# A change to a kernel

A Trainium2 kernel in Tile. Each change is traced through the code before it is run; then its result is given, and at the end why.

## The inputs

From the reference program:

~~~python
D_MODEL = 1024
BATCH = 1
SEQ = 512
DEPTH = 1
DEC_BATCH = 8
DEC_SEQ = 8
PAST_LEN = 4096
PAGE_SIZE = 128
N_MEM = 256
CONV_WIDTH = 3
D_CONV = D_MODEL
RWKV_HEAD = 64
RWKV_HEADS = D_MODEL // RWKV_HEAD
D_RWKV = RWKV_HEADS * RWKV_HEAD
DECAY_LORA = 64
ICL_LORA = 64
MEM_HEADS = 4
MEM_HEAD_DIM = D_MODEL // MEM_HEADS
D_MEM = MEM_HEADS * MEM_HEAD_DIM
N_BRANCH = 3
D_SHIFT = 3 * D_RWKV + DECAY_LORA + ICL_LORA
D_IN = 4 * D_CONV + D_SHIFT + D_RWKV + 2 * D_MEM + N_BRANCH * D_MODEL
NORM_EPS = 1e-6
GN_EPS = RWKV_HEAD * 1e-5
kernel_name = 'hybrid_shortconv_rwkv7_memxattn_step'
_first_inputs = setup_inputs
_narrow_inputs = setup_inputs
~~~

The reference program's inputs, by name, type and shape:

~~~text
x_prompt: float32 [1, 512, 1024]
x_sample: float32 [8, 8, 1024]
mem_prompt: float32 [1, 256, 1024]
cache_mem_k: float32 [1, 8, 256, 4, 256]
cache_mem_v: float32 [1, 8, 256, 4, 256]
state_conv: float32 [1, 8, 2, 1024]
state_shift: float32 [1, 8, 3200]
state_wkv: float32 [1, 8, 16, 64, 64]
norm_in: float32 [1, 1024]
w_in: float32 [1, 1024, 13440]
conv_w: float32 [1, 3, 1024]
conv_b: float32 [1, 1024]
shift_mu: float32 [1, 3200]
decay_w0: float32 [1, 1024]
decay_up: float32 [1, 64, 1024]
icl_a0: float32 [1, 1024]
icl_up: float32 [1, 64, 1024]
k_k: float32 [1, 1024]
k_a: float32 [1, 1024]
r_k: float32 [1, 16, 64]
ln_x_g: float32 [1, 1024]
ln_x_b: float32 [1, 1024]
norm_mem: float32 [1, 1024]
w_mem_kv: float32 [1, 1024, 2048]
w_branch: float32 [1, 3, 1024, 1024]
w_out: float32 [1, 1024, 1024]
norm_final: float32 [1024]
~~~

## The kernel

This version passes the check below. Parts that the changes do not touch are left out, as marked.

~~~python
from contextlib import ExitStack
import numpy as np
import concourse.bass as bass
import concourse.tile as tile
from concourse import mybir
from concourse._compat import with_exitstack
F32 = mybir.dt.float32
F32R = mybir.dt.float32r
AF = mybir.ActivationFunctionType
ALU = mybir.AluOpType
AX = mybir.AxisListType
PSUM = bass.MemoryType.PSUM
DRAM = bass.MemoryType.DRAM
TICK = [0]
KBUF = (7, 9)
KB = 2
WARM = 12
XS = (2, 3, 5, 6)
AH = 3
LK = 1
XL2 = 4
MLAG = 51
XLAG = 19
CB = 2
MANUAL = {mybir.EngineType.PE}
T = 576
HT = 288
CD = float(np.exp(-0.5))
PCOL = {}
# ... lines 30 to 35 left out
NPAR = _n
CCOL = {}
# ... lines 38 to 41 left out
NCONST = _n
WH, WB, WC, WG, WP, WGR, WQ, WGM, WM = 0, 8, 16, 24, 32, 57, 65, 73, (81, 89, 97)
def v3(t):
    return t.rearrange("p (h t) -> p h t", h=2)
def pr(t):
    return v3(t)[:, :, 0:256]
def sm(t):
    return v3(t)[:, :, 256:288]
def cs(c):
    return slice(c * 64, c * 64 + 64)
def c9(t):
    return t.rearrange("p (c t) -> p c t", t=64)
def f2(t, c):
    return t[:, c].rearrange("p n t -> p (n t)")
PARTS = ((slice(0, 256), 256), (slice(256, 576), 320))
@with_exitstack
def hybrid_step(ctx, tc, x_nat, x_t, mem_t, w_in, w_br, w_mk, w_mv, w_o, kc, vc, swkv,
# ... lines 59 to 61 left out
    V, S, G, TE, DMA = (nc.vector, nc.scalar, nc.gpsimd, nc.tensor, nc.sync)
    def tt(e, out, a, b, op):
        e.tensor_tensor(out=out, in0=a, in1=b, op=op)
    def stt(out, a, s, b, op0, op1):
        V.scalar_tensor_tensor(out=out, in0=a, scalar=s, in1=b, op0=op0, op1=op1)
    def act(out, in_, f=AF.Copy, **k):
        S.activation(out, in_, f, **k)
    ctx.enter_context(tc.manual_schedule(engines=MANUAL))
    cst = ctx.enter_context(tc.tile_pool(name="cst", bufs=1))
    wp = ctx.enter_context(tc.tile_pool(name="wp", bufs=2))
    keep = ctx.enter_context(tc.tile_pool(name="keep", bufs=1))
    drp = ctx.enter_context(tc.tile_pool(name="drp", bufs=2, space=DRAM))
    pm = ctx.enter_context(tc.tile_pool(name="pm", bufs=2, space=PSUM))
    psd = ctx.enter_context(tc.tile_pool(name="psd", bufs=2, space=PSUM))
    pch = ctx.enter_context(tc.tile_pool(name="pch", bufs=1, space=PSUM))
    NC1 = CCOL["init"][0]
    idt = cst.tile([128, 128], F32, name="idt")
    NX = NC1 - 128
    con = cst.tile([128, NX + 200 + 128 + T // 2], F32, name="con", tag="cx")
    par = cst.tile([128, NPAR], F32, name="par")
    DMA.dma_start(out=par, in_=par_d)
    def cc(n):
        a, b = CCOL[n]
        return con[:, a - 128:b - 128]
    def pc(n, j):
        a = PCOL[n][0] + j
        return par[:, a:a + 1]
    def pcs(n):
        a, b = PCOL[n]
        return par[:, a:b]
# ... lines 92 to 94 left out
    nhalf = cst.tile([128, 16], F32, name="nhalf")
# ... lines 96 to 100 left out
    omm = cst.tile([128, 25], F32, name="omm")
    V.tensor_scalar(omm, pcs("mu"), -1.0, 1.0, op0=ALU.mult, op1=ALU.add)
    w0h = cst.tile([128, 16], F32, name="w0h")
    a, b = PCOL["w0"][0], PCOL["a0"][1]
    V.tensor_scalar(w0h, par[:, a:b], 0.5, None, op0=ALU.mult)
    kah = cst.tile([128, 16], F32, name="kah")
    V.tensor_scalar(kah[:, 0:8], pcs("k_a"), 0.5, None, op0=ALU.mult)
    V.tensor_scalar(kah[:, 8:16], pcs("k_a"), -0.5, 1.0, op0=ALU.mult, op1=ALU.add)
    cvo = cst.tile([128, 8, 18], F32, name="cvo")
    sho = cst.tile([128, 25, 9], F32, name="sho")
    xh = keep.tile([128, 8, T], F32R, name="xh", tag="s1")
    xl = keep.tile([128, 8, T], F32R, name="xl", tag="s2")
    def inv_rms(tr, ntok, half, pool, ones, lags, out):
        nt = (ntok + 127) // 128
        sq = pool.tile([128, ntok], F32, name="sq")
        for k in range(8):
            t = pool.tile([128, ntok], F32, name="xn", bufs=2)
            act(sq if k == 0 else t, tr[k], AF.Square)
            if k:
                tt(V, sq, sq, t, ALU.add)
        yield lags[0]
        z = psd.tile([128, 512], F32, name="s")
        ss = pool.tile([128, nt], F32, name="ss")
        rs = pool.tile([128, nt], F32, name="rs%d" % nt)
        for i in range(nt):
            n = min(128, ntok - i * 128)
            TE.matmul(z[0:n, i:i + 1], sq[:, i * 128:i * 128 + n], ones[:, 0:1], start=True, stop=True)
        nf = ntok // 128
        for q in (slice(0, nf), slice(nf, nt))[:1 + (nt > nf)]:
            n = 128 if q.start == 0 else ntok - nf * 128
            V.tensor_scalar(ss[0:n, q], z[0:n, q], 1.0 / 1024, 1e-6, op0=ALU.mult, op1=ALU.add)
            tt(G, rs[0:n, q], ss[0:n, q], nhalf[0:n, q], ALU.pow)
        dgs = []
        for i in range(nt):
            n = min(128, ntok - i * 128)
            dg = pool.tile([128, 128], F32, name="dg%d" % i)
            V.tensor_scalar(dg[0:n], ident[0:n], rs[0:n, i:i + 1], None, op0=ALU.mult)
            dgs.append(dg)
        yield lags[1]
        bc = [pch.tile([128, 512], F32, name=n) for n in "co"[:ntok // half]]
        for i in range(nt):
            n = min(128, ntok - i * 128)
            t0 = i * 128
            while t0 < i * 128 + n:
                h = t0 // half
                t1 = min(i * 128 + n, (h + 1) * half)
                TE.matmul(bc[h][:, t0 - h * half:t1 - h * half], ones[0:n],
                          dgs[i][0:n, t0 - i * 128:t1 - i * 128], start=True, stop=True)
                t0 = t1
        out += [rs, bc]
    lw = [cst.tile([128, 1024], F32R, name="lw%d" % i) for i in range(2)]
    up, dn = slice(0, 64), slice(64, 128)
    def stacks(out, a, b):
        act(out[0][up], a[up])
        act(out[1][dn], a[dn])
        act(out[0][dn], b[dn])
        act(out[1][up], b[up])
    def lora_weights(pool):
        for i in range(2):
            cols = slice(512 * i, 512 * i + 512)
            a, b = (pool.tile([128, 512], F32, name="lt", bufs=4) for _ in range(2))
            DMA.dma_start(out=a, in_=lora_d[:, cols])
            DMA.dma_start(out=b[up], in_=lora_d[dn, cols])
            DMA.dma_start(out=b[dn], in_=lora_d[up, cols])
            stacks([w[:, cols] for w in lw], a, b)
            for o, q in ((0, dn), (1, up)):
                tt(V, lw[o][q, cols], b[q], lw[o][q, cols].bitcast(F32), ALU.subtract)
    lo_eng = [G]
    nload = [0]
    def wload(src, pool=wp, bufs=(3, 3)):
        out = []
        for i in range(2):
            w = pool.tile([128, 512], F32, name="w", bufs=bufs[0])
            DMA.dma_start(out=w, in_=src[:, i * 512:i * 512 + 512])
            h = pool.tile([128, 512], F32R, name="wh", bufs=bufs[1])
            l = pool.tile([128, 512], F32R, name="wl", bufs=bufs[1])
            act(h, w)
            tt(lo_eng[nload[0] % len(lo_eng)], l, w, h.bitcast(F32), ALU.subtract)
            nload[0] += 1
            out.append((h, l))
        return out
    def mm(src, rh=None, rl=None, n=HT, ps=None, parts=None):
        rh, rl = (xh, xl) if rh is None else (rh, rl)
        if parts is None:
            parts = wload(src.rearrange("p k f -> p (k f)"))
        nh = 1 if n == 256 else 2
        if ps is None:
            ps = pm.tile([128, 2, 512], F32, name="m")
        for k in range(8):
            h, l = parts[k // 4]
            f = slice(k % 4 * 128, k % 4 * 128 + 128)
            for i, (a, b) in enumerate(((h, rh), (h, rl), (l, rh))):
                for hf in range(nh):
                    TE.matmul(ps[:, hf, :n], a[:, f], b[:, k, hf * n:hf * n + n],
                              start=(k == 0 and i == 0), stop=(k == 7 and i == 2))
                if nh == 2 or i:
                    yield
        return ps
    def m3(ps):
        return ps[:, :, 0:HT]
    class Lane:
        def __init__(self):
            self.q, self.cur, self.wait = [], None, 0
        def busy(self):
            return self.cur is not None or bool(self.q)
        def step(self):
            if self.wait > 0:
                self.wait -= 1
                return
            if self.cur is None:
                if not self.q:
                    return
                self.cur = self.q.pop(0)
            try:
                self.wait = next(self.cur) or 0
            except StopIteration:
                self.cur, self.wait = None, 0
    chain_lane, post_lane, prep_lane, inv_lane, mrg_lane = (Lane() for _ in range(5))
    lanes = [chain_lane, post_lane, mrg_lane, inv_lane, prep_lane]
    def drive(main):
        for _ in main:
            TICK[0] += 1
            for ln in lanes:
                ln.step()
    SLOTS = ("s3", "s3c", "s3d", "s3b")
    with tc.tile_pool(name="xi", bufs=1) as xi:
        mtr = xi.tile([128, 8, 256], F32, name="mtr")
        trs = [keep.tile([128, 2, T], F32, name="tr", tag=t) for t in SLOTS]
        tr = [trs[k // 2][:, k % 2, :] for k in range(8)]
        ones = xi.tile([128, 128], F32, name="ones")
        V.memset(ones, 1.0)
        mh = xi.tile([128, 8, 256], F32R, name="mh")
        ml = xi.tile([128, 8, 256], F32R, name="ml")
        def mem():
            for k in range(8):
                g = pc("norm_mem", k)
                act(mh[:, k, :], mtr[:, k, :], scale=g)
                stt(ml[:, k, :], mtr[:, k, :], g, mh[:, k, :].bitcast(F32), ALU.mult, ALU.subtract)
        mrs, xrs = [], []
        kst = keep.tile([128, 8, 256], F32, name="kst", tag="s4")
        bcs = xi.tile([128, 256], F32, name="bcs")
        def mem_rms():
            yield from inv_rms([mtr[:, k, :] for k in range(8)], 256, 256, xi, ones, (MLAG, 8), mrs)
            act(bcs, mrs[1][0][:, 0:256])
        def norm_x():
            yield from inv_rms(tr, T, HT, xi, ones, (XLAG, XL2), xrs)
            for k in range(8):
                xn = xi.tile([128, T], F32, name="xn", bufs=2)
                for h in range(2):
                    stt(v3(xn)[:, h], v3(tr[k])[:, h], pc("norm_in", k), xrs[1][h][:, 0:HT], ALU.mult, ALU.mult)
                act(xh[:, k, :], xn)
                tt(V, xl[:, k, :], xn, xh[:, k, :].bitcast(F32), ALU.subtract)
        def kout(j, ps):
            while not mrs:
                yield 0
            tt(V, kst[:, j, :], ps[:, j % 2, 0:256], bcs, ALU.mult)
            if j % 4 == 3:
                S.dma_start(out=o_mk[j - 3:j + 1].rearrange("j p m -> p j m"), in_=kst[:, j - 3:j + 1, :])
        def ahead(n):
            if n < 8:
                nxt.append(wload(w_mk[n].rearrange("p k f -> p (k f)"), xi, KBUF))
            elif n < 16:
                nxt.append(wload(w_mv[n - 8], xi, KBUF))
        nxt = []
        def load_x(j):
            for i in range(4):
                if XS[i] == j:
                    DMA.dma_start(out=trs[i], in_=x_t[:, 2 * i:2 * i + 2])
                    if i == 3:
                        prep_lane.q.append(norm_x())
        def kv():
            z = psd.tile([128, 512], F32, name="s")
# ... lines 273 to 283 left out
            for j in range(8):
                if j % 2 == 0:
                    ps = pm.tile([128, 2, 512], F32, name="m")
# ... lines 287 to 290 left out
            pv = [pm.tile([128, 2, 512], F32, name="m") for _ in range(2)]
# ... lines 292 to 308 left out
            for t in range(2):
                st = xi.tile([128, 1024], F32, name="vst")
# ... lines 311 to 317 left out
    def slots(tag, n):
        t = keep.tile([128, n, T], F32, name="t" + tag, tag=tag)
        return [t[:, j, :] for j in range(n)]
    yc = sum((slots(t, 2) for t in SLOTS[:3]), [])
    orw = slots("s4", 7)
    el = ctx.enter_context(tc.tile_pool(name="el", bufs=1, reuse_waits="tile"))
    def etile(tag, dt=F32, **k):
        return el.tile([128, T], dt, name="e" + tag, tag=tag, **k)
    EARLY = [(i, j) for i in (2, 1) for j in range(8)]
    gates = {}
    QT = ("r", "k", "A", "B", "C", "D", "E1", "F")
    qt = []
    def queries():
        for j in range(8):
            ps = yield from mm(w_in[WQ + j])
            t = etile(QT[j])
            act(v3(t), m3(ps), scale=1.0 / 16)
            qt.append(t)
            yield "tile"
    with ExitStack() as rctx:
        shf = rctx.enter_context(tc.tile_pool(name="shf", bufs=1, reuse_waits="tile"))
        rw = rctx.enter_context(tc.tile_pool(name="rw", bufs=2, reuse_waits="tile"))
        cvp = rctx.enter_context(tc.tile_pool(name="cvp", bufs=1, reuse_waits="tile"))
        def shift(ps, idx, out, flat=True):
            E = shf.tile([128, 513 + 72], F32, name="E", tag="E")
# ... lines 343 to 365 left out
        def conv(j):
            U = cvp.tile([128, 514 + 80], F32, name="U")
# ... lines 368 to 371 left out
            c = cvp.tile([128, T], F32, name="c")
# ... lines 373 to 386 left out
            def up(i):
                return U[:, i:i + 512].rearrange("p (h t) -> p h t", h=2)
            def us(i, hf):
                return Us[:, 4 * hf:4 * hf + 4, i:i + 8]
            def ys(hf):
                return v3(y)[:, hf, 256:288].rearrange("p (b t) -> p b t", t=8)
            cb = pc("conv_b", j)
# ... lines 394 to 405 left out
            th = cvp.tile([128, T], F32, name="c")
# ... lines 407 to 410 left out
        def early_gates():
            for i, j in EARLY:
                ps = yield from mm(w_in[WM[i] + j])
                t = cvp.tile([128, T], F32, name="c")
                act(v3(t), m3(ps), AF.Tanh, scale=0.5)
                d = gates[i, j] = drp.tile([128, T], F32, name="gate%d%d" % (i, j), bufs=1)
                S.dma_start(out=d, in_=t)
                yield "tile"
        lxt = keep.tile([128, 2, T], F32R, name="lx", tag="s3b")
        lx = [lxt[:, i, :] for i in range(2)]
        xlo = [keep.tile([128, T], F32R, name="xlo", tag="s4b"),
               rw.tile([128, T], F32R, name="xlo1", bufs=1)]
        blkr = rw.tile([128, 128], F32R, name="blkr", bufs=1)
        def lora():
            act(blkr, cc("blk"))
            ps = yield from mm(w_in[WP + 24])
            lor, swp = etile("A"), etile("B")
            shift(ps, 24, lor)
            act(lor[up], lor[up], AF.Tanh)
            S.dma_start(out=swp[dn], in_=lor[up])
            S.dma_start(out=swp[up], in_=lor[dn])
            stacks(lx, lor, swp)
            for o, (a, b) in enumerate(((lor, swp), (swp, lor))):
                tt(V, xlo[o][up], a[up], lx[o][up].bitcast(F32), ALU.subtract)
                tt(V, xlo[o][dn], b[dn], lx[o][dn].bitcast(F32), ALU.subtract)
        sb = rw.tile([128, 2, 128], F32, name="sb", bufs=1)
        G.memset(sb, 0.0)
        zini = rw.tile([108, 352], F32, name="zini", bufs=1)
        S.dma_start(out=zini, in_=const_d[0:108, NC1:NC1 + 352])
        osb = []
        for i in range(2):
            t = rw.tile([128, 5, 2, 64], F32, name="osb%d" % i, bufs=1)
# ... lines 443 to 445 left out
        def stile():
            return psd.tile([128, 512], F32, name="s")
# ... lines 448 to 452 left out
        HOPU = 7
        HOP = 7
        READY = 92
        def proj(p, i):
            ps = yield from mm(w_in[WP + 8 * i + p])
            if i < 2:
                t = etile("rk"[i])
                shift(ps, 8 * i + p, t)
            else:
                t = fvas[p]
                shift(ps, 8 * i + p, t[:, :, 0, :], flat=False)
            got[p, i] = t
        got, fvas = {}, {}
        def prep(p):
            r, k = got[p, 0], got[p, 1]
            fs = slice(p * 128, p * 128 + 128)
            A = etile("A")
            B = etile("B")
            C = etile("C")
            D = etile("D")
            E1 = etile("E1")
            F = etile("F")
            R = etile("R")
# ... lines 476 to 499 left out
            rn = rw.tile([128, 9, 2], F32, name="rn", bufs=3)
# ... lines 501 to 509 left out
            fkb = rw.tile([128, 9, 2, 64], F32, name="fkb", bufs=2)
            fva = fvas[p] = rw.tile([128, 9, 3, 64], F32, name="fva", bufs=2)
# ... lines 512 to 516 left out
            pcl = rw.tile([128, 16], F32, name="pcl")
# ... lines 518 to 520 left out
            def ar(c):
                return fva[:, c, 1:3, :].rearrange("p n t -> p (n t)")
            msk = rw.tile([128, 2, 9, 128], F32, name="msk")
# ... lines 524 to 545 left out
            scr = drp.tile([36, 32, 32], F32, name="scr")
            sco = drp.tile([36, 33, 32], F32, name="sco")
# ... lines 548 to 554 left out
            nin = rw.tile([108, 32, 32], F32, name="nin", bufs=1)
# ... lines 556 to 562 left out
            eh, el_ = etile("R", F32R), etile("A", F32R)
# ... lines 564 to 579 left out
        def invert(p, msk, mu_, nin, sco, fkb, fva, pcl, rn):
            yield 28
            zp = pch.tile([128, 512], F32, name="c")
            Z = zp[0:108, 0:352].rearrange("p (m k) -> p m k", k=32)
            tmp = rw.tile([108, 11 * 32], F32, name="tmp", bufs=1)
# ... lines 585 to 602 left out
        def merge(p, msk, fkb, fva, pcl, rn, ready):
# ... lines 604 to 606 left out
            def move(g):
# ... lines 608 to 610 left out
                t = rw.tile([128, 4, 128], F32, name="chk%d" % g, bufs=1)
# ... lines 612 to 618 left out
                t = rw.tile([128, 4, 128], F32, name="vu%d" % g, bufs=1)
# ... lines 620 to 622 left out
            def chunk_rows(out, z, cl):
                act(out[0:64], z[0:64])
                n = cl.stop - cl.start
                tt(V, out[64:128].rearrange("p c (h t) -> p c h t", h=2),
                   z[64:128].rearrange("p c (h t) -> p c h t", h=2),
                   rn[64:128, cl, :].unsqueeze(3).to_broadcast([64, n, 2, 64]), ALU.mult)
            def wy(cl):
# ... lines 630 to 632 left out
                def heads(z, h):
                    return z[hr[h], 0:64 * n].rearrange("p (c t) -> p c t", c=n)
# ... lines 635 to 639 left out
                yt = el.tile([128, n, 128], F32, name="yt", tag="v", bufs=2)
# ... lines 641 to 658 left out
            rws = rw.tile([128, 2, 64], F32, name="rws", bufs=1)
# ... lines 660 to 664 left out
            t1 = el.tile([128, 16, 32], F32, name="t1", tag="v", bufs=2)
# ... lines 666 to 668 left out
            z = stile()
            def group(u):
                q, n = 32 * (u % 4), 32 * (u // 4)
                return z[q:q + 32, n:n + 32]
# ... lines 673 to 698 left out
            t = rw.tile([128, 2, 128], F32, name="chs", bufs=1)
# ... lines 700 to 709 left out
        def chain(p, msk, fva, chk, vu, ys, rws, pcl):
            zsb = rw.tile([128, 2, 64], F32, name="zsb", bufs=1)
            def sample_s0():
                z = stile()
                z3 = z[:, 0:128].rearrange("p (n t) -> p n t", n=2)
                for b in range(8):
                    for h in range(2):
                        rows = slice(64 * h, 64 * h + 64)
                        TE.matmul(z3[rows, :, 8 * b:8 * b + 8], S0[rows, cs(b)], rws[rows, :, 8 * b:8 * b + 8],
                                  start=True, stop=True)
                act(zsb, z3)
            ob = osb[p % 2]
            for c in range(9):
                while ys[c] is None:
                    yield 0
                if c == 4:
                    while snew[0] < p:
                        yield 0
                    S0 = rw.tile([128, 512], F32, name="S0", bufs=1)
# ... lines 729 to 736 left out
                if c == g0:
                    po = pch.tile([128, 512], F32, name="o")
# ... lines 739 to 754 left out
                if c < 8:
                    ps = po[:, 256 + (c - g0) * 128:384 + (c - g0) * 128]
                    TE.matmul(ps, chk[c], vu[c], start=(c == 0), stop=(c % 2 == 1), skip_group_check=True)
                    for h in range(2):
# ... lines 759 to 761 left out
                        if c:
                            stt(d, b, pcl[rows, c:c + 1], d, ALU.mult, ALU.add)
                        else:
                            V.tensor_scalar(d, b, pcl[rows, c:c + 1], None, op0=ALU.mult)
                if last:
                    for q in range(n):
# ... lines 768 to 770 left out
            for h in range(2):
                rows = slice(64 * h, 64 * h + 64)
                S.dma_start(out=o_wp[p, rows, :], in_=sb[rows, 0, h * 64:h * 64 + 64])
            done[0] = p + 1
            post_lane.q.append(post(p, S0, vu[8], chk[8], pcl))
        def post(p, S0, vu8, chk8, pcl):
            ms = [rw.tile([128, 8, 64], F32, name="mb", tag="mb", bufs=1),
                  el.tile([128, 8, 64], F32, name="mb1", tag="v", bufs=2)]
# ... lines 779 to 782 left out
            for h in range(2):
                TE.matmul(z[64 * h:64 * h + 64], chk8[:, h * 64:h * 64 + 64], ms[h].rearrange("p b v -> p (b v)"),
                          start=True, stop=True)
            tt(V, S0, z, S0, ALU.add)
            snew[0] = p + 1
            tt(G, S0.rearrange("p (b v) -> p b v", b=8), S0.rearrange("p (b v) -> p b v", b=8),
# ... lines 789 to 792 left out
            st = rw.tile([128, 3, 10], F32, name="st", bufs=1)
            V.tensor_reduce(st[:, 0, :], of, axis=AX.X, op=ALU.add)
            V.tensor_scalar(st[:, 0, :], st[:, 0, :], 1.0 / 64, None, op0=ALU.mult)
            tt(G, of, of, st[:, 0, :].unsqueeze(2).to_broadcast([128, 10, 64]), ALU.subtract)
            yield 1
            sq = rw.tile([128, 10, 64], F32, name="sq", tag="mb", bufs=1)
            act(sq, of, AF.Square)
            V.tensor_reduce(st[:, 1, :], sq, axis=AX.X, op=ALU.add)
            G.tensor_scalar(st[:, 1, :], st[:, 1, :], 1.0 / 64, 64e-5, op0=ALU.mult, op1=ALU.add)
            tt(G, st[:, 2, :], st[:, 1, :], nhalf[:, 0:10], ALU.pow)
            yield 12
# ... lines 804 to 809 left out
            gn = shf.tile([128, T], F32, name="gn", tag="E")
            act(pr(gn), z.rearrange("p (h t) -> p h t", h=2), AF.Identity, scale=pc("ln_g", p), bias=pc("ln_b", p))
            z = stile()
            TE.transpose(z[:, 0:128], sq2[:, 4, :], ident)
            act(sm(gn), z[:, 0:64].rearrange("p (h t) -> p h t", h=2), AF.Identity, scale=pc("ln_g", p), bias=pc("ln_b", p))
            tt(G, orw[p], orw[p], gn, ALU.add)
        def rwkv_main():
            yield from lora()
            n = [0, 0]
            def filler():
                es = early_gates()
                def one():
                    for x in es:
                        yield x
                        if x == "tile":
                            return
                    yield
                    yield "tile"
                for j in range(8):
                    while j >= 6 and want[0] < 8:
                        yield from one()
                    yield from conv(j)
# ... lines 832 to 834 left out
            cg = filler()
            more = True
            while True:
                p = n[0] // 2
                if n[1] in fvas:
                    yield from proj(n[1], 2)
                    n[1] += 1
                elif p < 8 and want[0] >= p:
                    yield from proj(p, n[0] % 2)
                    n[0] += 1
                    if n[0] % 2 == 0:
                        prep_lane.q.append(prep(p))
                elif more:
                    more = False
                    for x in cg:
                        if x == "tile":
                            more = True
                            break
                        yield
                elif any(ln.busy() for ln in lanes) or n[1] < 8:
                    yield
                else:
                    return
        drive(rwkv_main())
    S.dma_start(out=o_conv, in_=cvo)
    S.dma_start(out=o_shift, in_=sho)
    late = ctx.enter_context(tc.tile_pool(name="late", bufs=1, reuse_waits="tile"))
    acc = late.tile([128, 8, T], F32, name="acc")
    def split(ys):
        yh = late.tile([128, 8, T], F32R, name="yh", tag="yh")
        yl = late.tile([128, 8, T], F32R, name="yl", tag="yl")
        for k in range(8):
            act(yh[:, k, :], ys[k])
            tt(V, yl[:, k, :], ys[k], yh[:, k, :].bitcast(F32), ALU.subtract)
        return yh, yl
    def branch(i, yh, yl, first=False, merged=None):
        for j in range(8):
            if (i, j) in gates:
                th = etile("v", bufs=2)
                DMA.dma_start(out=th, in_=gates[i, j])
            else:
                ps = yield from mm(w_in[WM[i] + j])
                th = etile("v", bufs=2)
                act(v3(th), m3(ps), AF.Tanh, scale=0.5)
            ps = yield from mm(w_br[8 * i + j], yh, yl)
            if first:
                stt(v3(acc[:, j, :]), v3(th), 1.0, m3(ps), ALU.add, ALU.mult)
                continue
            stt(v3(th), v3(th), 1.0, m3(ps), ALU.add, ALU.mult)
            if merged is None:
                tt(G, acc[:, j, :], acc[:, j, :], th, ALU.add)
            else:
                mgh, mgl = merged
                tt(G, th, acc[:, j, :], th, ALU.add)
                act(mgh[j], th, scale=0.5)
                stt(mgl[:, j, :], th, 0.5, mgh[j].bitcast(F32), ALU.mult, ALU.subtract)
    parts = split(yc)
    kvt = []
    def load_kv(h, tag):
        t = keep.tile([128, 2, 2, 256], F32, name="kv", tag=tag)
        DMA.dma_start(out=t[:, 0], in_=o_mk[2 * h:2 * h + 2].rearrange("j p m -> p j m"))
        DMA.dma_start(out=t[:, 1], in_=o_mv[:, h * 256:h * 256 + 256].rearrange("(i p) f -> p i f", p=128))
        kvt.append(t)
    for h in range(3):
        load_kv(h, SLOTS[h])
    kvl = keep.tile([128, 2, 2, 256], F32R, name="kvl", tag=SLOTS[3])
    def stile():
        return psd.tile([128, 512], F32, name="s")
    with ExitStack() as actx:
        wk = actx.enter_context(tc.tile_pool(name="wk", bufs=2, reuse_waits="tile"))
        def softmax(z):
            mx = wk.tile([128, 2, 2], F32, name="mx")
            zz = z.rearrange("p (i m) -> p i m", i=2)
            V.tensor_reduce(mx[:, 0, :], zz, axis=AX.X, op=ALU.max, negate=True)
            pe = el.tile([128, 2, 256], F32, name="pe", tag="R")
            for i in range(2):
                act(pe[:, i, :], zz[:, i, :], AF.Exp, bias=mx[:, 0, i:i + 1], accum_out=mx[:, 1, i:i + 1])
            rc = wk.tile([128, 2], F32, name="rc")
            V.reciprocal(rc, mx[:, 1, :])
            tt(G, pe, pe, rc.unsqueeze(2).to_broadcast([128, 2, 256]), ALU.mult)
            return pe
        turn = [0]
        def halves(hi, lo, x):
            act(hi, x)
            tt(V, lo, x, hi.bitcast(F32), ALU.subtract)
        ql = cst.tile([128, 2, 512], F32R, name="ql", tag="cx")
        qh = lw[0].rearrange("p (d t) -> p d t", d=2)
        kh = lw[1][:, 0:512].rearrange("p (d m) -> p d m", d=2)
        vh = lw[1][:, 512:1024].rearrange("p (m f) -> p m f", m=2)
        def split_qk(h):
            for d in range(2):
                halves(qh[:, d].rearrange("p (h t) -> p h t", h=2), ql[:, d].rearrange("p (h t) -> p h t", h=2),
                       pr(qt[2 * h + d]))
            halves(kh, kvl[:, 0], kvt[h][:, 0])
        def three(out, terms):
            n = 3 * len(terms)
            for i, (a, b) in enumerate((x, y) for (xh_, xl_), (yh_, yl_) in terms
                                       for x, y in ((xh_, yh_), (xh_, yl_), (xl_, yh_))):
                TE.matmul(out, a, b, start=(i == 0), stop=(i == n - 1))
        def attend_prompt():
# ... lines 935 to 937 left out
            for h in range(4):
                vl = kvl[:, 1]
                halves(vh, vl, kvt[h][:, 1])
                if h == 1:
                    load_kv(3, SLOTS[0])
                ph = wk.tile([128, 2, 4, 128], F32R, name="ph", bufs=1)
                pl = wk.tile([128, 2, 4, 128], F32R, name="pl", bufs=1)
                for g in range(2):
# ... lines 946 to 962 left out
                    z = z.rearrange("p (m i t) -> p m i t", m=2, i=2)
                    gs = slice(2 * g, 2 * g + 2)
                    act(ph[:, :, gs, :], z)
                    tt(V, pl[:, :, gs, :], z, ph[:, :, gs, :].bitcast(F32), ALU.subtract)
                    yield 7
                if h < 3:
                    split_qk(h + 1)
                for d in range(2):
                    z = stile()
                    fs = slice(d * 128, d * 128 + 128)
                    three(z, [((vh[:, mt, fs], vl[:, mt, fs]),
                               (ph[:, mt].rearrange("p i t -> p (i t)"), pl[:, mt].rearrange("p i t -> p (i t)")))
                              for mt in range(2)])
                    act(pr(qt[2 * h + d]), z.rearrange("p (h t) -> p h t", h=2))
                    yield 7
        qb = wk.tile([128, 8, 8, 32], F32, name="qb", bufs=1)
        V.memset(qb, 0.0)
        for j in range(8):
            h = j // 2
            for s in range(2):
                V.tensor_copy(qb[:, j, 4 * s:4 * s + 4, h * 8:h * 8 + 8],
                              sm(qt[j])[:, s].rearrange("p (b t) -> p b t", t=8))
        def attend_sample():
            def cache(src):
                t = wk.tile([128, 1024], F32, name="kb", bufs=KB)
                DMA.dma_start(out=t, in_=src)
                return t
            nxt = [cache(kc[0, 0]), cache(kc[0, 1])]
            yield 41
            zs = pch.tile([128, 512], F32, name="c")
            for n in range(16):
                g, j = n // 8, n % 8
                if n < 14:
                    nxt.append(cache(kc[(n + 2) // 8, (n + 2) % 8]))
                kb = nxt.pop(0).rearrange("p (b m) -> p b m", b=4)
                for b in range(4):
                    TE.matmul(zs[32 * b:32 * b + 32, g * 256:g * 256 + 256], qb[:, j, 4 * g + b, :],
                              kb[:, b, :], start=(j == 0), stop=(j == 7))
                yield 9
            nxt = [cache(vc[0, 0:128]), cache(vc[0, 128:256])]
            while turn[0]:
                yield 0
# ... lines 1005 to 1022 left out
            zo = pch.tile([128, 512], F32, name="o")
            for n in range(16):
                b, mt = n // 2, n % 2
                g, bb = b // 4, b % 4
                if n < 14:
                    nxt.append(cache(vc[(n + 2) // 2, (n + 2) % 2 * 128:(n + 2) % 2 * 128 + 128]))
                vb = nxt.pop(0)
                for h in range(4):
                    TE.matmul(zo[32 * h:32 * h + 32, g * 256:g * 256 + 256], pz[:, mt, b, h, :],
                              vb[:, h * 256:h * 256 + 256], start=(bb == 0 and mt == 0),
                              stop=(bb == 3 and mt == 1))
                yield 6
            while turn[0]:
                yield 0
            turn[0] = 1
            so = el.tile([128, 2, 2, 128], F32, name="so", tag="R")
# ... lines 1039 to 1045 left out
            for j in range(8):
                act(sm(qt[j]), z[:, j % 2 * 256:j % 2 * 256 + 256].rearrange("p (g h t) -> p g h t", g=2, h=4)[:, :, j // 2, :])
        chain_lane.q.append(attend_prompt())
        post_lane.q.append(attend_sample())
        def first():
            yield from branch(0, *parts, first=True)
            while chain_lane.busy() or post_lane.busy():
                yield
        drive(first())
    def gate(w, ys):
        for j in range(8):
            ps = yield from mm(w_in[w + j])
            th = etile("v", bufs=2)
            act(v3(th), m3(ps), AF.Tanh, scale=0.5)
            stt(v3(th), v3(th), 1.0, m3(ps), ALU.add, ALU.mult)
            stt(ys[j], th, 0.5, ys[j], ALU.mult, ALU.mult)
    drive(gate(WGM, qt))
    drive(branch(2, *split(qt)))
    ow = orw
    drive(gate(WGR, ow))
    fin = ctx.enter_context(tc.tile_pool(name="fin", bufs=1, reuse_waits="tile"))
    mgl = fin.tile([128, 8, T], F32R, name="mgl")
    mgh = [etile(t, F32R) for t in QT]
    parts = split(ow)
    wo = []
    def wout(n, lag):
        def place(pool, *parts):
            r = []
            for tag, m in parts:
                t = pool.tile([128, m, 512], F32R, name="wo" + tag, tag=tag)
                r += [t[:, i, :] for i in range(m)]
            return r
        if n == 0:
            h, l = place(keep, *((t, 2) for t in SLOTS)), place(keep, ("s4", 7), ("s4b", 1))
        else:
            h, l = place(late, ("yh", 8)), place(late, ("yl", 8))
        wo.append((h, l))
        for k in range(8):
            w = wp.tile([128, 512], F32, name="w", bufs=3)
            DMA.dma_start(out=w, in_=w_o[k, :, n * 512:n * 512 + 512])
            act(h[k], w)
            tt(G if k % 2 else V, l[k], w, h[k].bitcast(F32), ALU.subtract)
            yield lag
    nt = 16 - sum((1, j) in gates for j in range(8))
    prep_lane.q.append(wout(0, min(27, (24 * nt - 16) // 8 - 1)))
    drive(branch(1, *parts, merged=(mgh, mgl)))
    for _ in wout(1, 0):
        pass
    res = keep.tile([128, 4, 1024], F32, name="res", tag="s1")
    DMA.dma_start(out=res, in_=x_nat[0:512, :].rearrange("(i p) f -> p i f", p=128))
    re2 = keep.tile([128, 4, 1024], F32, name="re2", tag="s2")
    DMA.dma_start(out=re2[0:64, 0, :], in_=x_nat[512:576, :])
    nfb = re2[:, 3, :]
    DMA.dma_start(out=nfb, in_=nfin.partition_broadcast(128))
    fs_ = fin.tile([128, 5, 5], F32, name="fs_")
    for hf in range(2):
        h, l = wo[hf]
        for i in range(5):
            n = 128 if i < 4 else 64
            last = hf == 1 and i == 4
            f = fs_[0:n, i]
            y = (res[:, i, :] if i < 4 else re2[0:n, 0, :])
            ot = re2[0:n, 1 + i % 2, :]
            for q, (c0, c1) in enumerate(((0, 256), (256, 512)) if last else ((0, 512),)):
                ps = pm.tile([128, 2, 512], F32, name="m")
                for k in range(8):
                    for m, (a, b) in enumerate(((mgh[k], h), (mgh[k], l), (mgl[:, k, :], h))):
                        TE.matmul(ps[0:n, 0, 0:c1 - c0], a[:, i * 128:i * 128 + n], b[k][:, c0:c1],
                                  start=(k == 0 and m == 0), stop=(k == 7 and m == 2))
                hs = slice(hf * 512 + c0, hf * 512 + c1)
                tt(V, y[:, hs], ps[0:n, 0, 0:c1 - c0], y[:, hs], ALU.add)
                act(ot[:, hs], y[:, hs], AF.Square, scale=1.0 / 32, accum_out=f[:, hf + q:hf + q + 1])
                if hf:
                    tt(V, y[:, hs], y[:, hs], nfb[0:n, hs], ALU.mult)
                else:
                    V.tensor_scalar(f[:, 0:1], f[:, 0:1], 1e-6, None, op0=ALU.add)
                    tt(G, y[:, hs], y[:, hs], nfb[0:n, hs], ALU.mult)
            if hf:
                if last:
                    tt(G, f[:, 0:1], f[:, 0:1], f[:, 1:2], ALU.add)
                tt(G, f[:, 3:4], f[:, 0:1], f[:, hf + q:hf + q + 1], ALU.add)
                tt(G, f[:, 4:5], f[:, 3:4], nhalf[0:n, 0:1], ALU.pow)
                act(ot[:, 0:512], y[:, 0:512], scale=f[:, 4:5])
                DMA.dma_start(out=o_y[i * 128:i * 128 + n, 0:512], in_=ot[:, 0:512])
                V.tensor_scalar(ot[:, 512:1024], y[:, 512:1024], f[:, 4:5], None, op0=ALU.mult)
                S.dma_start(out=o_y[i * 128:i * 128 + n, 512:1024], in_=ot[:, 512:1024])
def _consts():
    c = np.zeros((128, NCONST), np.float32)
    def put(n, a):
        lo, hi = CCOL[n]
        c[:a.shape[0], lo:hi] = a.reshape(a.shape[0], -1)
    put("ident", np.eye(128, dtype=np.float32))
    s, t = np.meshgrid(np.arange(64), np.arange(64), indexing="ij")
    for n, same in (("mgp", np.ones((64, 64), bool)), ("mgs", (s // 8) == (t // 8))):
        m = np.concatenate([(s < t) & same, (s <= t) & same], axis=1)
        put(n, np.concatenate([m, m], axis=0).astype(np.float32))
    i = np.arange(128)
    put("blk", (i[:, None] // 64 == i[None, :] // 64).astype(np.float32))
    put("sel", ((i[:, None] % 64) // 8 == np.arange(8)[None, :]).astype(np.float32))
    z = np.zeros((3, 36, 11, 32), np.float32)
    for q in range(3):
# ... lines 1147 to 1151 left out
def _tok(xp_, xs_):
    p = xp_.reshape(2, 256, -1)
    s = xs_.reshape(2, 32, -1)
    return np.concatenate([p, s], axis=1).reshape(T, -1)
def _feat(a, k):
    a = a.reshape(a.shape[:-1] + (k, 128))
    return np.moveaxis(np.moveaxis(a, -1, 0), -1, 1)
def kernel(**inputs):
    import concourse.bacc as bacc
    from concourse.bass_utils import run_bass_kernel_spmd
    I = {k: np.asarray(v) for k, v in inputs.items()}
    xt = _tok(I["x_prompt"], I["x_sample"])
    mem = I["mem_prompt"][0]
    def tiles(w):
        n = w.shape[1] // 128
        return w.reshape(8, 128, n, 128).transpose(2, 1, 0, 3)
# ... lines 1168 to 1177 left out
    arrays = {
        "x_nat": xt, "x_t": xt.T.reshape(8, 128, T).transpose(1, 0, 2),
        "mem_t": mem.T.reshape(8, 128, 256).transpose(1, 0, 2),
        "w_in": tiles(I["w_in"][0]),
        "w_br": np.concatenate([tiles(I["w_branch"][0, i]) for i in range(3)], axis=0),
        "w_mk": tiles(wkv[:, :1024]), "w_mv": wkv[:, 1024:].reshape(8, 128, 1024),
        "w_o": I["w_out"][0].reshape(8, 128, 1024),
# ... lines 1185 to 1188 left out
    outs = {"o_y": (T, 1024), "o_mk": (8, 128, 256), "o_mv": (256, 1024), "o_conv": (128, 8, 18),
            "o_shift": (128, 25, 9), "o_wp": (8, 128, 64), "o_ws": (8, 128, 512)}
    nc = bacc.Bacc("TRN2", target_bir_lowering=False, num_devices=1)
    args = []
    for n in arrays:
        arrays[n] = np.ascontiguousarray(arrays[n])
        args.append(nc.dram_tensor(n + "_in", arrays[n].shape, mybir.dt.from_np(arrays[n].dtype), kind="ExternalInput").ap())
    for n, s in outs.items():
        args.append(nc.dram_tensor(n, s, F32, kind="ExternalOutput").ap())
# ... lines 1198 to 1200 left out
    R = {n: np.asarray(r[n]).reshape(s) for n, s in outs.items()}
    y = R["o_y"].reshape(2, HT, 1024)
    yp = y[:, :256].reshape(1, 512, 1024)
    ys = y[:, 256:].reshape(8, 8, 1024)
    mk = R["o_mk"].reshape(1024, 256).T.reshape(1, 1, 256, 4, 256)
    mv = R["o_mv"].reshape(1, 1, 256, 4, 256)
# ... lines 1207 to 1217 left out
~~~

## The check

Each version is built for the chip and then run in the instruction-level simulator with its race detector on. The run must end, and the outputs must be finite and agree with the reference within bounds. A version can fail by a data race, a semaphore race, a deadlock, NaN or inf, wrong values, a read of memory that it has not written, or a refusal by the build. The simulator fills memory that was never written with NaN and refuses most reads of bytes that still belong to an earlier tile. Tile gives a tile its slot at its first write; tiles of one tag take their slots in the order in which the code first writes them, while other ready work may be reordered; a deadlock over slots is found when the kernel is built.

## Change 1, to the kernel above

~~~diff
--- before.py
+++ after.py
@@ -148,7 +148,7 @@
                           dgs[i][0:n, t0 - i * 128:t1 - i * 128], start=True, stop=True)
                 t0 = t1
         out += [rs, bc]
-    lw = [cst.tile([128, 1024], F32R, name="lw%d" % i) for i in range(2)]
+    lw = [cst.tile([128, 1024], F32R, name="lw%d" % i, tag="lw%d" % i) for i in range(2)]
     up, dn = slice(0, 64), slice(64, 128)
     def stacks(out, a, b):
         act(out[0][up], a[up])
@@ -859,7 +859,8 @@
     S.dma_start(out=o_conv, in_=cvo)
     S.dma_start(out=o_shift, in_=sho)
     late = ctx.enter_context(tc.tile_pool(name="late", bufs=1, reuse_waits="tile"))
-    acc = late.tile([128, 8, T], F32, name="acc")
+    accr = late.tile([128, 8, T], F32R, name="acc")
+    acc = accr.bitcast(F32)
     def split(ys):
         yh = late.tile([128, 8, T], F32R, name="yh", tag="yh")
         yl = late.tile([128, 8, T], F32R, name="yl", tag="yl")
@@ -1052,21 +1053,142 @@
             while chain_lane.busy() or post_lane.busy():
                 yield
         drive(first())
-    def gate(w, ys):
-        for j in range(8):
+    def gate(w, ys, P):
+        for j in PAIRS:
             ps = yield from mm(w_in[w + j])
             th = etile("v", bufs=2)
             act(v3(th), m3(ps), AF.Tanh, scale=0.5)
             stt(v3(th), v3(th), 1.0, m3(ps), ALU.add, ALU.mult)
             stt(ys[j], th, 0.5, ys[j], ALU.mult, ALU.mult)
-    drive(gate(WGM, qt))
-    drive(branch(2, *split(qt)))
+            if j > 3:
+                P.pair(ys, j - 4)
+    sp = ctx.enter_context(tc.tile_pool(name="sp", bufs=1, reuse_waits="tile"))
+    fs_ = sp.tile([128, 5, 5], F32, name="fs_")
+    H0, H1 = slice(0, HT), slice(HT, T)
+    class Parts:
+        def __init__(self):
+            self.h = late.tile([128, 8, T], F32R, name="yh", tag="yh")
+            self.l = late.tile([128, 8, T], F32R, name="yl", tag="yl")
+            self.t42 = []
+            for i in range(2):
+                a, b = (keep.tile([128, 2, T], F32R, name="t42", tag=t) for t in SLOTS[2 * i:2 * i + 2])
+                self.t42.append((a, b))
+            self.t3 = [sp.tile([128, 4, HT], F32R, name="t3" + n) for n in "hl"]
+        def pair(self, ys, k):
+            a, b = ys[k], ys[k + 4]
+            def two(x, h, l):
+                act(h, x)
+                tt(V, l, x, h.bitcast(F32), ALU.subtract)
+            t3 = sp.tile([128, HT], F32, name="t3")
+            tt(V, t3, b[:, H1], a[:, H1], ALU.subtract)
+            tt(V, a[:, H1], a[:, H1], a[:, H0], ALU.subtract)
+            two(a, self.h[:, k, :], self.l[:, k, :])
+            two(b, self.h[:, k + 4, :], self.l[:, k + 4, :])
+            tt(V, b[:, H1], b[:, H1], a[:, H1], ALU.subtract)
+            tt(V, b[:, H0], b[:, H0], b[:, H1], ALU.subtract)
+            two(t3, self.t3[0][:, k, :], self.t3[1][:, k, :])
+            h, l = self.t42[k // 2]
+            two(b, h[:, k % 2, :], l[:, k % 2, :])
+        def op(self, n, k, lo):
+            y = self.l if lo else self.h
+            if n == "B11":
+                return y[:, k, H0]
+            if n == "T1":
+                return y[:, k, H1]
+            if n == "B21":
+                return y[:, k + 4, H0]
+            if n == "B22":
+                return y[:, k + 4, H1]
+            if n == "T3":
+                return self.t3[lo][:, k, :]
+            return self.t42[k // 2][lo][:, k % 2, H0 if n == "T4" else H1]
+    def raw(src, half):
+        t = sp.tile([128, 512], F32, name="a", bufs=7)
+        DMA.dma_start(out=t, in_=src.rearrange("p k f -> p (k f)")[:, half * 512:half * 512 + 512])
+        return t
+    def load_group(s0, s1):
+        a11, a21, a22 = raw(s0, 0), raw(s1, 0), raw(s1, 1)
+        s = sp.tile([128, 512], F32, name="a", bufs=7)
+        return a11, a21, a22, s, raw(s0, 1)
+    def group(raws, P):
+        a11, a21, a22, s1w, a12 = raws
+        def hl(w):
+            h = wp.tile([128, 512], F32R, name="wh", bufs=3)
+            l = wp.tile([128, 512], F32R, name="wl", bufs=3)
+            act(h, w)
+            tt(V, l, w, h.bitcast(F32), ALU.subtract)
+            return h, l
+        X = pm.tile([128, 2, 512], F32, name="m")
+        Y = pm.tile([128, 2, 512], F32, name="m")
+        a, b, e, c = (z[:, i, 0:HT] for z in (X, Y) for i in range(2))
+        def prod(bank, w, n, start, stop):
+            for k in range(4):
+                f = slice(k * 128, k * 128 + 128)
+                for i, (wi, lo) in enumerate(((0, 0), (0, 1), (1, 0))):
+                    TE.matmul(bank, w[wi][:, f], P.op(n, k, lo), start=(start and k == 0 and i == 0),
+                              stop=(stop and k == 3 and i == 2), skip_group_check=True)
+                    if (k * 3 + i) % 2:
+                        yield
+        r0 = etile("R")
+        r1 = cst.tile([128, T], F32, name="r1", tag="cx")
+        w = hl(a11)
+        tt(V, s1w, a21, a22, ALU.add)
+        yield from prod(a, w, "B11", True, False)
+        act(r0[:, H0], a)
+        w = hl(s1w)
+        tt(V, a21, a11, a21, ALU.subtract)
+        tt(V, a11, s1w, a11, ALU.subtract)
+        yield from prod(e, w, "T1", True, False)
+        act(r1[:, H1], e)
+        w = hl(a12)
+        tt(V, a12, a12, a11, ALU.subtract)
+        yield from prod(b, w, "B21", True, True)
+        yield from prod(a, hl(a11), "T2", False, False)
+        act(r0[:, H1], a)
+        yield from prod(e, hl(a12), "B22", False, True)
+        yield from prod(a, hl(a21), "T3", False, True)
+        act(r1[:, H0], a)
+        tt(V, r0[:, H0], b, r0[:, H0], ALU.add)
+        tt(V, r1[:, H1], r1[:, H0], r1[:, H1], ALU.add)
+        yield from prod(c, hl(a22), "T4", True, True)
+        tt(V, r0[:, H1], e, r0[:, H1], ALU.add)
+        tt(V, r1[:, H0], c, r1[:, H0], ALU.add)
+        return r0, r1
+    def branch_w(i, P, mgh=None):
+        nxt = [load_group(w_br[8 * i], w_br[8 * i + 1])]
+        for g in range(4):
+            ths = []
+            for j in (2 * g, 2 * g + 1):
+                if (i, j) in gates:
+                    th = etile("v", bufs=2)
+                    DMA.dma_start(out=th, in_=gates[i, j])
+                else:
+                    ps = yield from mm(w_in[WM[i] + j])
+                    th = etile("v", bufs=2)
+                    act(v3(th), m3(ps), AF.Tanh, scale=0.5)
+                ths.append(th)
+            raws = nxt.pop()
+            if g < 3:
+                nxt.append(load_group(w_br[8 * i + 2 * g + 2], w_br[8 * i + 2 * g + 3]))
+            rows = yield from group(raws, P)
+            for j, th, r in zip((2 * g, 2 * g + 1), ths, rows):
+                stt(th, th, 1.0, r, ALU.add, ALU.mult)
+                ac = acc[:, j, :]
+                if mgh is None:
+                    tt(G, ac, ac, th, ALU.add)
+                else:
+                    tt(G, th, ac, th, ALU.add)
+                    act(mgh[j], th, scale=0.5)
+                    stt(mgl[:, j, :], th, 0.5, mgh[j].bitcast(F32), ALU.mult, ALU.subtract)
+    PAIRS = (0, 4, 1, 5, 2, 6, 3, 7)
+    P = Parts()
+    drive(gate(WGM, qt, P))
+    drive(branch_w(2, P))
     ow = orw
-    drive(gate(WGR, ow))
-    fin = ctx.enter_context(tc.tile_pool(name="fin", bufs=1, reuse_waits="tile"))
-    mgl = fin.tile([128, 8, T], F32R, name="mgl")
+    P = Parts()
+    drive(gate(WGR, ow, P))
+    mgl = accr
     mgh = [etile(t, F32R) for t in QT]
-    parts = split(ow)
     wo = []
     def wout(n, lag):
         def place(pool, *parts):
@@ -1076,7 +1198,7 @@
                 r += [t[:, i, :] for i in range(m)]
             return r
         if n == 0:
-            h, l = place(keep, *((t, 2) for t in SLOTS)), place(keep, ("s4", 7), ("s4b", 1))
+            h, l = place(keep, ("s1", 8)), place(keep, ("s2", 8))
         else:
             h, l = place(late, ("yh", 8)), place(late, ("yl", 8))
         wo.append((h, l))
@@ -1086,26 +1208,28 @@
             act(h[k], w)
             tt(G if k % 2 else V, l[k], w, h[k].bitcast(F32), ALU.subtract)
             yield lag
-    nt = 16 - sum((1, j) in gates for j in range(8))
-    prep_lane.q.append(wout(0, min(27, (24 * nt - 16) // 8 - 1)))
-    drive(branch(1, *parts, merged=(mgh, mgl)))
+    nt = 8 - sum((1, j) in gates for j in range(8))
+    prep_lane.q.append(wout(0, (168 + 24 * nt - 16) // 8 - 1))
+    drive(branch_w(1, P, mgh))
     for _ in wout(1, 0):
         pass
-    res = keep.tile([128, 4, 1024], F32, name="res", tag="s1")
-    DMA.dma_start(out=res, in_=x_nat[0:512, :].rearrange("(i p) f -> p i f", p=128))
-    re2 = keep.tile([128, 4, 1024], F32, name="re2", tag="s2")
-    DMA.dma_start(out=re2[0:64, 0, :], in_=x_nat[512:576, :])
-    nfb = re2[:, 3, :]
+    res = keep.tile([128, 3, 1024], F32, name="res", tag="s4")
+    DMA.dma_start(out=res, in_=x_nat[0:384, :].rearrange("(i p) f -> p i f", p=128))
+    rs3 = keep.tile([128, 1024], F32, name="rs3", tag=SLOTS[2])
+    DMA.dma_start(out=rs3, in_=x_nat[384:512, :])
+    rs4 = cst.tile([128, 1024], F32, name="rs4", tag="lw0")
+    DMA.dma_start(out=rs4[0:64], in_=x_nat[512:576, :])
+    nfb = cst.tile([128, 1024], F32, name="nfb", tag="lw1")
     DMA.dma_start(out=nfb, in_=nfin.partition_broadcast(128))
-    fs_ = fin.tile([128, 5, 5], F32, name="fs_")
+    ots = [keep.tile([128, 1024], F32, name="ot", tag=t) for t in SLOTS[0:2]]
     for hf in range(2):
         h, l = wo[hf]
         for i in range(5):
             n = 128 if i < 4 else 64
             last = hf == 1 and i == 4
             f = fs_[0:n, i]
-            y = (res[:, i, :] if i < 4 else re2[0:n, 0, :])
-            ot = re2[0:n, 1 + i % 2, :]
+            y = (res[:, i, :] if i < 3 else rs3 if i < 4 else rs4[0:n])
+            ot = ots[i % 2][0:n]
             for q, (c0, c1) in enumerate(((0, 256), (256, 512)) if last else ((0, 512),)):
                 ps = pm.tile([128, 2, 512], F32, name="m")
                 for k in range(8):
~~~

### Trace

1. The hunks in order:
   - `lw` gets explicit tags `lw0` and `lw1`.
   - `acc` becomes a F32 view of the F32R tile `accr`.
   - `gate` takes `P` and visits pairs.
   - New pool `sp` holds `fs_`, `t3h`, `t3l`, `t3` and tag `a` with bufs=7.
   - `Parts` takes `yh`, `yl` and the four SLOTS tags.
   - `group` takes two `m` PSUM tiles X and Y (four banks), tag `R` and tag `cx`.
   - `branch_w` prefetches one group ahead.
   - `mgl` aliases `accr`.
   - `wout(0)` moves to `s1` and `s2`.
   - Residuals move to `s4`, SLOTS[2] and `lw0`, and `nfb` to `lw1`. The output staging goes to SLOTS[0:2].

2. Algebra of `pair`, with B11=a[H0], B12=a[H1], B21=b[H0], B22=b[H1].
   - `t3`=B22-B12.
   - a[H1]=T1=B12-B11, and `two(a)` stores B11|T1.
   - `two(b)` stores B21|B22 before b changes.
   - Then b[H1]=B22-T1=T2 and b[H0]=B21-T2=T4.
   - `op` returns H0 for T4 and H1 for T2, which matches.
   - For k=0, `PAIRS` gates 0 and then 4. `j > 3` gives pair(ys,0), so both rows exist. The last is j=7, pair 3.

3. Algebra of `group`.
   - S1=a21+a22, then a21=a11-a21=S3, then a11=S1-a11=S2, then a12=a12-S2=S4. Each original is split by `hl` first, where it is needed.
   - Bank a: M1, then +S2·T2, then +S3·T3. r0[H0]=M1, r0[H1]=U2, r1[H0]=U3.
   - Bank e: S1·T1, then +S4·B22. r1[H1]=M5.
   - Finals: C11=M2+M1, C22=U3+M5, C12=e+U2, C21=c+U3, where T4 carries the opposite sign and makes c positive.
   - All four are the wanted products.

4. Do the partial sums survive in PSUM? X and Y have one bank for each of a, b, e, c, each 288 fp32 wide. `start` is true once in each bank. The Trainium skill's PSUM page says that first_mm clears only the bank it writes, and that a synchronised read in the middle of a group is allowed. The ScalarE copy of a and the next matmul into a touch the same tile, so the dependency tracking orders them. No fault here.

5. Operands. `stt(th, th, 1.0, r, ...)` reads two SBUF tensors at partition 0. `tt(V, r0[:, H0], b, r0[:, H0])` has one PSUM input. `tt(V, r0[:, H1], e, ...)` also has one. GpSimd sees `acc` and `th`, both in SBUF. These are legal.

6. Tag sizes per partition.
   - `s1` is 18432 B and takes 8·512·4=16384.
   - `s4` holds 7·576·4=16128 and takes 3·4096=12288.
   - A SLOTS tag holds 4608 and takes 4096.
   - `lw0` holds 4096 and takes 4096.
   - `cx` receives r1 at 2304, below `ql` at 4096.
   - `sp` is about 14336+9216+1152+100=24804 B, against the removed `fin` at about 18532. It opens after `wk` closes, whose `kb`, `qb`, `ph` and `pl` alone take 8192+8192+4096+4096=24576 B.
   - The total cannot be formed from the printed lines, and the growth is small.

7. Slots of tag `a`, bufs=7. `load_group` runs
   `a11, a21, a22 = raw(s0, 0), raw(s1, 0), raw(s1, 1)`, then `s = sp.tile(... name="a", bufs=7)`, then `raw(s0, 1)`.
   Each `raw` writes its tile by DMA at once. `s` is only declared. Its first write is `tt(V, s1w, a21, a22, ALU.add)` inside `group`. Is that before or after the prefetch of the next group?

8. Trip g=0 of `branch_w(2, P)`.
   - Before the loop, the first writes are a11, a21, a22, a12 of group 0: four slots.
   - In the loop, `raws = nxt.pop()` comes first. Then, since `g < 3`, `nxt.append(load_group(...))` runs before `yield from group(raws, P)`.
   - It writes a11', a21', a22': slots five, six and seven. Then a12' is the eighth tile first written.
   - s of group 0 is the ninth.

9. Can one of group 0's four tiles be released before s is written?
   - a21 and a22 are read by the s1w add itself, and later by `hl(a21)` and `hl(a22)`.
   - a11 is read by `tt(V, a11, s1w, a11, ...)`, which needs s.
   - a12 is rewritten by `tt(V, a12, a12, a11, ...)`, where a11 is S2 and so needs s.
   - None can be released earlier.
   - Group 1's tiles cannot be released earlier either: each has a use that needs group 1's own s, which is first written after s of group 0.

10. Could the add take a slot ahead of a12'? Tiles of one tag are first written in the order in which the code writes them, so s stands behind a12'. In any case all seven slots are held once a22' is loaded. The cycle is: a12' waits for a release in group 0, that release waits for s, and s waits behind a12'. The place of `s` before the last `raw` would count only if slots were given at the tile() call. In that order the eighth tile would be a22', which could wait for a11 with s already placed. The stated rule is first write, so this order does not help.

11. Is there a later trip that differs? The stall is already met at g=0, in the first `branch_w`. At g=3 no prefetch happens, but that trip is not reached.

12. Remaining places.
   - `mgl = accr`: for each j, `tt(G, th, ac, th)` reads acc[j], and then the `stt` writes mgl[j] on the same tile. This is tracked. Every row is rewritten as F32R before the final matmuls.
   - `wout(0)` on `s1`/`s2` must wait for the last read of xh by an ungated `mm` in branch 1. Its `w` staging shares bufs=3 with those `mm` loads. How many (1, j) are gated depends on `filler`, which is partly left out, so this stays unjudged.
   - `ths` holds both slots of `v`, and the next group's `th` comes after the two `stt` reads. This is sound.
   - r1 in `cx`, one slot, is released by its `stt` before the next group writes it. Also sound.

13. Weighing. The algebra, banks, operand rules and tag sizes hold. Tag `a` needs eight first-written tiles while the ninth, s, is what lets any of them go, and it has seven slots. On every schedule under the first-write rule this is a slot deadlock, to be found when the kernel is built. The forecast is a deadlock. The doubt left is whether the builder orders `s` otherwise.

Verdict before the run: it deadlocks (chance of passing: 14 in 100).

### Result

The version deadlocked.

~~~text
DeadlockException: Deadlock detected!
Tile res_14243 (needed by I-14244, InstDMACopy from kernel.py::1217) is waiting for a slot of tag 's4' of pool 'keep' (bufs=1); all of that tag's slots are held by ts4_816.
Tile a_11882 (needed by I-11883, InstDMACopy from kernel.py::1107) is waiting for a slot of tag 'a' (without tag= or offset=, a tile's tag is its name) of pool 'sp' (bufs=7); all of that tag's slots are held by a_11862, a_11864, a_11866, a_11869, a_11875, a_11877, a_11879.
Tile w_12517 (needed by I-12518, InstDMACopy from kernel.py::174) is waiting for a slot of tag 'w' (without tag= or offset=, a tile's tag is its name) of pool 'wp' (bufs=3); all of that tag's slots are held by w_12308, w_12314, w_12511.
Tile ev_12016 (needed by I-12017, InstDMACopy from kernel.py::1164) is waiting for a slot of tag 'v' of pool 'el' (bufs=2); all of that tag's slots are held by ev_11871, ev_11873.
If the tiles on a line above must be live at the same time, raise bufs= for their tag or give some of them another tag.
  line 1322, in kernel: with tile.TileContext(nc) as tc:
~~~

## Trying a fix

Steps 8 to 10 found it: a_11882 is a12', the seven holders are group 0's four tiles and three of group 1's; s needs its own slot. Likewise, wout(0)'s w tiles await s1/s2 while branch 1 still loads w and reads xh; it must start later.

~~~diff
--- before.py
+++ after.py
@@ -1104,10 +1104,10 @@
             return self.t42[k // 2][lo][:, k % 2, H0 if n == "T4" else H1]
     def raw(src, half):
-        t = sp.tile([128, 512], F32, name="a", bufs=7)
+        t = sp.tile([128, 512], F32, name="a", bufs=6)
         DMA.dma_start(out=t, in_=src.rearrange("p k f -> p (k f)")[:, half * 512:half * 512 + 512])
         return t
     def load_group(s0, s1):
         a11, a21, a22 = raw(s0, 0), raw(s1, 0), raw(s1, 1)
-        s = sp.tile([128, 512], F32, name="a", bufs=7)
+        s = sp.tile([128, 512], F32, name="asum", bufs=1)
         return a11, a21, a22, s, raw(s0, 1)
     def group(raws, P):
@@ -1210,5 +1210,6 @@
             yield lag
     nt = 8 - sum((1, j) in gates for j in range(8))
-    prep_lane.q.append(wout(0, (168 + 24 * nt - 16) // 8 - 1))
+    prep_lane.wait = 24 * nt + 126
+    prep_lane.q.append(wout(0, 4))
     drive(branch_w(1, P, mgh))
     for _ in wout(1, 0):
~~~

The sum no longer queues behind prefetches, so group 0 can release its tiles; six plus one slots keep the space total. The lane starts wout(0) after 24·nt+126 yields, past every mm of branch 1. Its eight steps, five yields apart, fit in the last group's 42. Uncertain remain the SBUF total, the F32R alias of acc and the mid-group PSUM reads, which the deadlock may have hidden. Chance of passing: 77 in 100.

The patched version was refused by the build.

~~~text
DOES NOT COMPILE: [INTERNAL_ERROR] [NCC_INLA001] Unhandled exception with message: === BIR verification failed ===
Reason: Instruction output is consumed by FP32r matmult I-14256 but is not rounded to FP32r
Instruction: I-9873
Opcode: TensorScalarPtr
Instruction Source: (TensorScalarPtr: I-9873)Source Kernel "kernel:"File "kernel.py",line 66
Output index: 0
Argument AP:
Access Pattern: [[4608,128],[1,576]]
Offset: 0
Memory Location: {acc_9656}@SB<0,149184>(128x18432)#Internal DebugInfo: <acc_9656||[128, 8, 576]>
[cut]
~~~

### A second try, on top of the first

The deadlock is gone; a refusal that it hid now shows. The message says that I-9873 writes acc_9656, which FP32r matmult I-14256 consumes, without rounding to FP32r. `acc = accr.bitcast(F32)` lets branch 0's `stt(v3(acc[:, j, :]), ...)` write plain F32, and `mgl = accr` then feeds the same tile to the final matmuls; the later F32R rewrite of each row does not satisfy the build. The change's alias set this off. The sum must remain F32, so mgl needs a separate F32R tile. Tag s4 holds 7·2304 = 16128 bytes and s4b 2304, exactly eight rows, and the rows of `ow` are dead after the second `gate`. That displaces res, whose 12288 bytes fit the 18432 of acc, dead after branch 1.

~~~diff
--- before.py
+++ after.py
@@ -860,6 +860,5 @@
     S.dma_start(out=o_shift, in_=sho)
     late = ctx.enter_context(tc.tile_pool(name="late", bufs=1, reuse_waits="tile"))
-    accr = late.tile([128, 8, T], F32R, name="acc")
-    acc = accr.bitcast(F32)
+    acc = late.tile([128, 8, T], F32, name="acc", tag="acc")
     def split(ys):
         yh = late.tile([128, 8, T], F32R, name="yh", tag="yh")
@@ -1180,5 +1179,5 @@
                     tt(G, th, ac, th, ALU.add)
                     act(mgh[j], th, scale=0.5)
-                    stt(mgl[:, j, :], th, 0.5, mgh[j].bitcast(F32), ALU.mult, ALU.subtract)
+                    stt(mgl[j], th, 0.5, mgh[j].bitcast(F32), ALU.mult, ALU.subtract)
     PAIRS = (0, 4, 1, 5, 2, 6, 3, 7)
     P = Parts()
@@ -1188,5 +1187,7 @@
     P = Parts()
     drive(gate(WGR, ow, P))
-    mgl = accr
+    mg7 = keep.tile([128, 7, T], F32R, name="mg7", tag="s4")
+    mg1 = keep.tile([128, 1, T], F32R, name="mg1", tag="s4b")
+    mgl = [mg7[:, i, :] for i in range(7)] + [mg1[:, 0, :]]
     mgh = [etile(t, F32R) for t in QT]
     wo = []
@@ -1215,5 +1216,5 @@
     for _ in wout(1, 0):
         pass
-    res = keep.tile([128, 3, 1024], F32, name="res", tag="s4")
+    res = late.tile([128, 3, 1024], F32, name="res", tag="acc")
     DMA.dma_start(out=res, in_=x_nat[0:384, :].rearrange("(i p) f -> p i f", p=128))
     rs3 = keep.tile([128, 1024], F32, name="rs3", tag=SLOTS[2])
@@ -1235,5 +1236,5 @@
                 ps = pm.tile([128, 2, 512], F32, name="m")
                 for k in range(8):
-                    for m, (a, b) in enumerate(((mgh[k], h), (mgh[k], l), (mgl[:, k, :], h))):
+                    for m, (a, b) in enumerate(((mgh[k], h), (mgh[k], l), (mgl[k], h))):
                         TE.matmul(ps[0:n, 0, 0:c1 - c0], a[:, i * 128:i * 128 + n], b[k][:, c0:c1],
                                   start=(k == 0 and m == 0), stop=(k == 7 and m == 2))
~~~

Every writer of mgl's two tiles now has an F32R output, and acc feeds no matmul, so the refusal should go. No pool grows, since each tag already holds what it receives. The slots free in order: `ow` before branch 1, acc before res. Another unrounded writer would be the same refusal at another place, but the printed operands show none. The mid-group PSUM reads and the numerical bounds remain untested. Chance of passing: 82 in 100.

The patched version passed the check.

The patched version passes, though it was not run on a chip. For the check, the patches cure the deadlock over tag `a` and the rounding refusal. It gives up spreading `wout(0)` over branch 1, the alias `mgl = accr` and the early `res` load, which now waits for `acc`. The `wout(0)` fault was inferred over left-out `filler` lines, and no run tested that hunk alone. The waiting `w` load in the message, at line 174, is in `wload`, so the message reports no wait of `wout(0)`. "The sum must remain F32" was not tested either.

## Why change 1 failed

The deciding rule is stated with the check: a slot is given at first write, and the tiles of one tag are first written in code order. Before the change no such queue existed: `wload` loaded each weight piece and split it at once, with no scratch sum in the tag of the loads.

The second fault follows the rule that the build's refusal prints. A computed output, such as this `TensorScalarPtr`'s, that an FP32r matmul consumes has to be rounded to FP32r when it is written. The build held the write of branch 0 against the shared tile, although every row is rewritten as F32R before the matmuls. Before the change, `mgl` had its own F32R tile in pool `fin` and `acc` fed no matmul.

On a chip. The build stops while the instructions are being ordered, so no program exists and nothing reaches a chip.

The trace in hindsight. Steps 7 to 10 decided the deadlock and hold. The byte sums of step 6 (24804, 18532 and 24576) also hold.

The result settles the doubt in step 13 about how the builder orders `s`. Step 12 tracked the order of accesses to `accr` and noted that every row is rewritten as F32R. That was not enough for the build, which refused the shared tile once the deadlock was gone. Step 13 was therefore wrong to say that the operand rules hold: it missed the rounding rule.

Step 12 left the start of `wout(0)` unjudged over left-out `filler`. The patched version delays that start, but whether the earlier one would have deadlocked was not run.

To carry over. When a prefetch is placed before the consumer of a bounded tag, count the tiles of that tag by first write, not by declaration, up to the write that lets any of them be released. A scratch tile declared early but first written after the prefetch counts last. When two views share a tile that feeds an FP32r matmul, check every writer of the tile, not only the last.
